# A change to a kernel

A Trainium2 kernel in raw Bass. Each change is traced through the code before it is run; then its result is given, and at the end why.

## The inputs

From the reference program:

~~~python
D_MODEL = 1024
BATCH = 1
SEQ = 1024
DEPTH = 2
DEC_BATCH = 8
DEC_SEQ = 4
PAST_LEN = 2048
PAGE_SIZE = 128
N_A = DEPTH // 2
N_B = DEPTH - N_A
POOL_WINDOWS = (2, 4, 8, 16)
N_POOL_GROUPS = len(POOL_WINDOWS)
W_A = 2 * D_MODEL
GW = W_A // N_POOL_GROUPS
POOL_BUF = max(POOL_WINDOWS) - 1
HEAD_DIM = 64
N_HEADS = D_MODEL // HEAD_DIM
W_B = N_HEADS * HEAD_DIM
Q_BLOCK = 128
EPS = 1e-6
NEG = -1e30
F_BIAS_CENTER = 3.0
kernel_name = 'yoco_pool_forgetting_attention_step'
_drawn_inputs = setup_inputs
def setup_inputs(seed: int = 0) -> dict:
    key = jax.random.key(seed)
    ks = jax.random.split(key, 24)
    f32 = jnp.float32
    n_pages = PAST_LEN // PAGE_SIZE
    n_used = DEC_BATCH * n_pages
    n_phys = n_used + n_used // 4
    nrm = lambda k, s, sc: jax.random.normal(k, s, f32) * sc
    page_table = jax.random.permutation(ks[0], n_phys)[:n_used].reshape(DEC_BATCH, n_pages).astype(jnp.int32)
    kv_w = jnp.concatenate([
        nrm(ks[1], (D_MODEL, 2 * W_B), D_MODEL ** -0.5),
        nrm(ks[2], (D_MODEL, N_HEADS), 0.1 * D_MODEL ** -0.5)], axis=1)
    return {
        'x_prompt': nrm(ks[3], (BATCH, SEQ, D_MODEL), 1.0),
        'x_sample': nrm(ks[4], (DEC_BATCH, DEC_SEQ, D_MODEL), 1.0),
        'state_pool': nrm(ks[5], (N_A, DEC_BATCH, POOL_BUF, W_A), 1.0),
        'cache_k': nrm(ks[6], (n_phys, PAGE_SIZE, N_HEADS, HEAD_DIM), 1.0),
        'cache_v': nrm(ks[7], (n_phys, PAGE_SIZE, N_HEADS, HEAD_DIM), 1.0),
        'cache_logf': jax.nn.log_sigmoid(F_BIAS_CENTER + nrm(ks[8], (n_phys, PAGE_SIZE, N_HEADS), 0.5)),
        'page_table': page_table,
        'c_prompt': nrm(ks[9], (BATCH, D_MODEL), 1.0),
        'c_sample': nrm(ks[10], (DEC_BATCH, D_MODEL), 1.0),
        'ada_w': nrm(ks[11], (DEPTH, D_MODEL, 3 * D_MODEL), 0.5 * D_MODEL ** -0.5),
        'ada_b': nrm(ks[12], (DEPTH, 3 * D_MODEL), 0.02),
        'pre_g': 1.0 + nrm(ks[13], (DEPTH, D_MODEL), 0.05),
        'post_g': 1.0 + nrm(ks[14], (DEPTH, D_MODEL), 0.05),
        'a_in_w': nrm(ks[15], (N_A, D_MODEL, 2 * W_A), D_MODEL ** -0.5),
        'a_grp_w': nrm(ks[16], (N_A, N_POOL_GROUPS, GW, GW), GW ** -0.5),
        'a_scale': 1.0 + nrm(ks[17], (N_A, W_A), 0.1),
        'a_out_w': nrm(ks[18], (N_A, W_A, D_MODEL), W_A ** -0.5),
        'kv_g': 1.0 + nrm(ks[19], (D_MODEL,), 0.05),
        'kv_w': kv_w,
        'f_b': F_BIAS_CENTER + nrm(ks[20], (N_HEADS,), 0.5),
        'b_in_w': nrm(ks[21], (N_B, D_MODEL, 2 * W_B), D_MODEL ** -0.5),
        'b_out_w': nrm(ks[22], (N_B, W_B, D_MODEL), W_B ** -0.5),
    }
def setup_inputs(seed=0):
    import zlib
    import numpy as np
    out = dict(_drawn_inputs(seed))
    spreads = {}
    factors = {'cache_logf': 3.233, 'post_g': 2.787}
    for name, (base, spread) in spreads.items():
        noise = np.random.default_rng([zlib.crc32(name.encode()), seed]).standard_normal(out[name].shape)
        drawn = base * np.exp(spread * noise) if base else spread * noise
        out[name] = __import__('jax').numpy.asarray(drawn.astype(out[name].dtype))
    for name, factor in factors.items():
        out[name] = (out[name] * factor).astype(out[name].dtype)
    return out
~~~

## The kernel

This version passes the check below. Parts that the changes do not touch are left out, as marked.

~~~python
from contextlib import ExitStack
import concourse.bass as bass
from concourse import mybir
ALU = mybir.AluOpType
ACT = mybir.ActivationFunctionType
AX_X = mybir.AxisListType.X
F32 = mybir.dt.float32
F32R = mybir.dt.float32r
I32 = mybir.dt.int32
P = 128
D = 1024
KD = D // P
SEQ = 1024
QB = SEQ // P
NB = 8
NT = 4
NS = NB * NT
# ... lines 18 to 30 left out
NH = 16
HD = 64
NP = NH // 2
PAGE = 128
NPG = 16
PAST = NPG * PAGE
NR = NH * NT
# ... lines 38 to 45 left out
QUAD = 32
# ... lines 47 to 104 left out
def build(nc, x_prompt, x_sample, state_pool, cache_k, cache_v, cache_logf, page_table, c_prompt,
# ... lines 106 to 125 left out
    def sem(name):
        stage_sems.append(nc.alloc_semaphore(name))
        return stage_sems[-1]
# ... lines 129 to 136 left out
    def scratch(name, shape):
        return nc.dram_tensor(name, shape, F32, kind="Internal").ap()
# ... lines 139 to 145 left out
    negF_d = scratch("negF_d", (NH, SEQ))
    G_d = scratch("G_d", (NB * NH, PAST + NS))
# ... lines 148 to 157 left out
    def w_tiles(mat, k0, kt, n0, n):
        return mat[k0 * P:(k0 + kt) * P, n0:n0 + n].rearrange("(k p) n -> p k n", p=P)
# ... lines 160 to 166 left out
    Ftok = keep.take("Ftok", [P, QB, NH])
    lf_s = keep.take("lf_s", [NS, NH])
# ... lines 169 to 176 left out
    LF_at = top - NPG * NB * NH * 4
    upper = Arena(LF_at)
    LF = upper.take("LF", [P, NPG, NB * NH])
# ... lines 180 to 198 left out
    def b_t(ap):
        return ap[:, :, 1:NCOND].unsqueeze(3).broadcast_to([P, KD, NB, NT])
    class NormedTranspose:
# ... lines 202 to 213 left out
        def parts(self, lo, hi):
            nt = len(self.targets)
            for n in range(lo, hi):
                g, k = self.rounds[n]
                for i, (k0, A, B) in enumerate(self.targets):
                    yield n * nt + i, k0, A, B, g, k, n
# ... lines 220 to 239 left out
        def act(self, act, lo=0, hi=None):
            for m, k0, A, B, g, k, n in self.parts(lo, len(self.rounds) if hi is None else hi):
# ... lines 242 to 248 left out
        def pool(self, pool, lo=0, hi=None):
            for m, k0, A, B, g, k, n in self.parts(lo, len(self.rounds) if hi is None else hi):
                if m % 2:
                    self.low_part(pool, m, k0, g, k)
        def dve(self, dve, link, lo=0, hi=None):
            tmp, hi = self.tmp, len(self.rounds) if hi is None else hi
            every = [(k0, g, k) for _, k0, _, _, g, k, _ in self.parts(0, len(self.rounds))]
            for m, k0, A, B, g, k, n in self.parts(lo, hi):
# ... lines 257 to 260 left out
                if B is not None:
                    ins = dve.tensor_scalar(t, src, A[:, k, 0:1], B[:, k, 0:1], ALU.mult, ALU.add)
# ... lines 263 to 276 left out
            for k0, A, B in self.targets:
# ... lines 278 to 280 left out
                for k in range(KD):
                    if B is not None:
                        bc = A[:, k, 1:NCOND].unsqueeze(2).broadcast_to([P, NB, NT])
# ... lines 284 to 287 left out
                if B is not None:
                    for k in range(KD):
                        bc = B[:, k, 1:NCOND].unsqueeze(2).broadcast_to([P, NB, NT])
# ... lines 291 to 295 left out
    def stage_entry():
# ... lines 297 to 308 left out
        scT = a.take("scT", [P, KD, QUAD])
# ... lines 310 to 323 left out
        ada.append(Arena(actL_at + (KD + GT) * SLOT).take("ada2", [P, 4 * BANK]))
# ... lines 325 to 330 left out
        for r, (n, k) in enumerate(items):
            count[r % 3] += 64 if k == KD else 32 if n == 1 else 16
            landings.append(count[r % 3])
        PH = KD
        jobs, kinds = [], []
        for gr in range(NG):
            c0 = gr * GT * P
            for i in range(GT):
                jobs.append(w_tiles(a_in_w[0], 0, KD, c0 + i * P, P))
                kinds.append(("u", gr, i))
            for i0 in range(0, GT, 2):
                for i in (i0, i0 + 1):
                    jobs.append(w_tiles(a_in_w[0], 0, KD, W_A + c0 + i * P, P))
                    kinds.append(("z", gr, i))
                for i in (i0, i0 + 1):
                    jobs.append(w_tiles(a_grp_w[0, gr], 0, GT, i * P, P))
                    kinds.append(("m", gr, i))
# ... lines 348 to 369 left out
        with nc.Block() as block:
            @block.sync
            def _(sp):
                def condition(r):
# ... lines 374 to 383 left out
                    if k == KD:
                        for q, (l, c) in enumerate(COLS[n]):
                            sp.dma_start(buf[q * QUAD:q * QUAD + NCOND, 0:BANK],
                                         ada_b[l:l + 1, c:c + BANK].broadcast_to([NCOND, BANK])).then_inc(landed, 16)
# ... lines 388 to 433 left out
            def _(pe):
                def condition(r):
                    n, k = items[r]
                    pe.wait_ge(s_ad[r % 3], landings[r])
                    for q in range(4):
                        mm = pe.matmul(ps[q * QUAD:(q + 1) * QUAD, 4 if n == 0 else 6, :], scT[:, k, :],
# ... lines 440 to 530 left out
            def _(act):
# ... lines 532 to 573 left out
                for n, (kind, gr, i) in enumerate(kinds):
                    j = gr * GT + i
                    A = acc[n % 2]
                    if kind == "m":
                        late_g.append(j)
                        continue
                    act.wait_ge(w["used"], n + 1)
                    if kind == "u":
# ... lines 582 to 592 left out
                        late_u.append(j)
# ... lines 594 to 601 left out
                    if gr == 1 and kind == "z" and i == GT - 1:
                        act.wait_ge(s_mrow, 2)
                        r = 2 * KD + 1
                        for q, (l, c) in enumerate(COLS[1]):
                            act.dma_start(gate_d[l, :, c - 2 * D:c - 2 * D + BANK],
                                          ada[r % 3][q * QUAD:q * QUAD + NCOND, 0:BANK]).then_inc(s_gates, 16)
# ... lines 608 to 614 left out
            def _(dve):
# ... lines 616 to 621 left out
                def modulation(n, l):
# ... lines 623 to 625 left out
                    for q in range(2):
                        k = slice(4 * q, 4 * q + 4)
                        ins = dve.scalar_tensor_tensor(
                            out=modA[:, l, k, :], in0=m[:, 2 + q, :, 0:NCOND], scalar=1.0,
                            in1=preg[:, l, k].unsqueeze(2).broadcast_to([P, 4, NCOND]), op0=ALU.add, op1=ALU.mult)
# ... lines 631 to 738 left out
    class GroupTranspose:
        def __init__(self, tag, targets, tmp):
# ... lines 741 to 744 left out
            for m in range(len(TOKEN_GROUPS) * KD * len(targets)):
                e = m % 2 if m >= (len(TOKEN_GROUPS) - 1) * KD * len(targets) else 0
                count[e] += 1
                self.lower.append((e, count[e]))
        def parts(self, g):
            nt = len(self.targets)
            for k in range(KD):
                for i, (k0, A, B) in enumerate(self.targets):
                    yield (g * KD + k) * nt + i, k0 + k, A, B, k
# ... lines 754 to 773 left out
        def act(self, act, g):
            n = self.cols(g).stop - self.cols(g).start
            for m, slot, A, B, k in self.parts(g):
# ... lines 777 to 783 left out
        def pool(self, pool, g):
            for m, slot, A, B, k in self.parts(g):
                if self.lower[m][0] == 1:
                    self.low_part(pool, g, m, slot)
        def dve(self, dve, g):
            c = self.cols(g)
            n, late = c.stop - c.start, []
            for m, slot, A, B, k in self.parts(g):
# ... lines 792 to 796 left out
                if B is not None:
                    ins = dve.tensor_scalar(t, src, A[:, k, 0:1], B[:, k, 0:1], ALU.mult, ALU.add)
# ... lines 799 to 801 left out
                if self.lower[m][0] == 0:
                    late.append((m, slot))
# ... lines 804 to 807 left out
        def dve_sample(self, dve, link):
# ... lines 809 to 816 left out
            for k0, A, B in self.targets:
                hi, lo = (x[:, k0:k0 + KD, SEQ:T] for x in (actH, actL))
                for k in range(KD):
                    if B is not None:
                        bc = A[:, k, 1:NCOND].unsqueeze(2).broadcast_to([P, NB, NT])
# ... lines 822 to 825 left out
                if B is not None:
                    for k in range(KD):
                        bc = B[:, k, 1:NCOND].unsqueeze(2).broadcast_to([P, NB, NT])
# ... lines 829 to 832 left out
    def stage_token_out(layer, mat, nk, load, x_src, targets):
# ... lines 834 to 857 left out
        with nc.Block() as block:
            @block.sync
            def _(sp):
                for g, tiles in enumerate(TOKEN_GROUPS):
                    for k in range(nk):
# ... lines 863 to 867 left out
                        if g == 0 and k == 4:
                            sp.dma_start(G[:, 0, :], gate_d[layer, 0:1, :].broadcast_to([P, D])).then_inc(s_g, 16)
                            sp.dma_start(postg[:, :], post_g[layer:layer + 1, :].broadcast_to([P, D])).then_inc(s_g, 16)
                            for b in range(NB):
                                sp.dma_start(G[b * NT:(b + 1) * NT, 1, :],
                                             gate_d[layer, 1 + b:2 + b, :].broadcast_to([NT, D])).then_inc(s_gs, 16)
# ... lines 874 to 1011 left out
    def stage_projections():
# ... lines 1013 to 1016 left out
        fx = a.take("fx", [NH, T])
        fe = a.take("fe", [NH, T])
        lfT = a.take("lfT", [NH, T])
        F = a.take("F", [NH, SEQ])
        fb = a.take("fb", [NH, 1])
        lrow = a.take("lrow", [P, TT, NH])
        kinds = [("k", p) for p in range(NP)] + [(x, p) for x in "vqz" for p in range(NP)]
        kinds.insert(2, ("f", 0))
        W = NH * HD
        col = {"k": (kv_w, 0), "v": (kv_w, W), "f": (kv_w, 2 * W), "q": (b_in_w[0], 0), "z": (b_in_w[0], W)}
        jobs = [w_tiles(col[x][0], 0, KD, col[x][1] + p * P, NH if x == "f" else P) for x, p in kinds]
# ... lines 1028 to 1051 left out
        with nc.Block() as block:
            @block.sync
            def _(sp):
# ... lines 1055 to 1059 left out
                for j, src in enumerate(jobs):
                    stream_weight(sp, w, j, src)
                    for t in range(4 * j, min(4 * j + 4, NB * NPG)):
                        sp.reg_load(reg, pt[0:1, t:t + 1])
                        page = bass.ds(sp.snap(reg, min_val=0, max_val=n_phys - 1), 1)
                        sp.dma_start(LF[:, t % NPG, t // NPG * NH:(t // NPG + 1) * NH],
# ... lines 1066 to 1071 left out
            def _(pe):
# ... lines 1073 to 1088 left out
                for i in range(TT):
                    r = rows_of(i)
                    mm = pe.transpose(ps[0:r, 0, i * NH:(i + 1) * NH], lfT[:, i * P:i * P + r], ident[0:NH, 0:NH])
                for i in range(QB):
                    mm = pe.transpose(ps[:, 0, (TT + i) * NH:(TT + i + 1) * NH], F[:, i * P:(i + 1) * P],
                                      ident[0:NH, 0:NH])
# ... lines 1095 to 1135 left out
            def _(dve):
                split_first_low(dve, w, jobs[0])
                dve.memset(F[:, :], 1.0).then_inc(s_ones, 1)
                for n, x in enumerate(kinds):
                    if x[0] == "f":
                        dve.wait_ge(w["used"], n + 1)
                        dve.wait_ge(s_fb, 16)
                        dve.tensor_scalar(as_thirds(fx[:, :]), acc[n % 2][0:NH, :, 0:CH], fb[:, 0:1], None,
# ... lines 1144 to 1160 left out
                link(dve, dve.tensor_copy(lrow[:, 0:QB, :], ps[:, 0, 0:QB * NH].rearrange("p (i h) -> p i h", h=NH)))
                link(dve, dve.tensor_copy(lf_s[:, :], ps[0:NS, 0, QB * NH:TT * NH]))
                link(dve, dve.tensor_copy(Ftok[:, :, :], ps[:, 0, TT * NH:(TT + QB) * NH].rearrange(
                    "p (i h) -> p i h", h=NH)))
                dve.tensor_copy(lrow[0:NS, QB, :], lf_s[:, :]).then_inc(s_lrow, 1)
    def stage_attention():
        a = Arena(act_at)
        HG, QUAD = 4, 32
        GC = D // HG
        KG = 4
        NBLK = QB + 1
        KT_at = a.at
        KT = a.take("KT", [P, 2, NP, KG * P])
        KT_end = a.at
        qT = a.take("qT", [P, 2, SEQ])
        kT = a.take("kT", [P, 2, SEQ])
        zT = a.take("zT", [P, 2, SEQ])
        Vt = a.take("Vt", [P, 2, QB, P])
        nF = a.take("nF", [P, 2, 2, SEQ])
        Sb = a.take("Sb", [P, 2, 2, NBLK * P])
        PT = a.take("PT", [P, 2, 2, BANK])
        nmax = a.take("nmax", [P, 2, 2, 2])
        rsum = a.take("rsum", [P, 2, 2, 2])
        rinv = a.take("rinv", [P, 2, 2, 2])
        diag = a.take("diag", [P, 2, 2, 2, P])
        ones = a.take("ones64", [P, HD])
        q_s = a.take("q_s", [P, NP, NS])
        k_s = a.take("k_s", [P, NP, NS])
        z_s = a.take("z_s", [P, NP, NS])
        v_s = a.take("v_s", [NS, D])
        qblk = a.take("qblk", [P, NP, NB, QUAD])
        Sd = a.take("Sd", [P, 2, PAST + NS])
        PTd = a.take("PTd", [P, NPG, HG, QUAD])
        PTn = a.take("PTn", [NS, HG * QUAD])
        O_sb = a.take("O_sb", [P, GC])
        B = a.take("B", [P, 2, PAST + NS])
        nmask = a.take("nmask", [P, 2 * NS - NT])
        pmax = a.take("pmax", [P, 2, 8])
        dstat = a.take("dstat", [P, 2, 4])
        ogp = a.take("ogp", [P, 2, SEQ])
        ogs = a.take("ogs", [P, NP, NS])
        assert a.at <= K_at, a.at - K_at
        a = Arena(K_at)
        K = a.take("K", [P, KR, D])
        V = a.take("V", [P, VR, D])
        b = Arena(KT_at + NP * KG * P * 4)
        X = b.take("X", [NS, NB, NH])
        bm = b.take("bm", [NS, NB, NH])
        tsel = b.take("tsel", [NS, NT])
        one = b.take("one", [P, 1])
        mpre = b.take("mpre", [P, P // NT, 2 * NS - NT])
        assert b.at <= KT_end
        LT, G = B[:, 0, 0:PAST + NT], B[:, 1, :]
        UN = NPG
        PAGES = NB * NPG
        V0 = UN + 6
        STEPS = PAGES + V0 + 1
        RN = NP * QB // 2
        LONG, SHORT = 0, 1
        G_NS, G_PTD, G_PTN, G_OS = 0, (4, 7, 8, 9), 5, 6
        NGR = NPG // KG
        def blocks(R):
            p, i = R // 4, R % 4
            return p, (QB - 1 - i, i)
        def chunk(R, c):
            p, (iL, iS) = blocks(R)
            if c < 2:
                return iL, 4 * c, (4 if c == 0 else iL - 3), 4 * c * P
            return iS, 0, iS + 1, (iL + 1) * P
        def row(R, u):
            p, i = blocks(R)
            return slice(0, (i[0] + 1) * P) if u == LONG else slice((i[0] + 1) * P, NBLK * P)
        def side_work(s):
            g, r = s % UN, s // UN - 1
            if r < 0:
                return None
            if g == G_NS and r < NB:
                return "score", r, 0
            if g in G_PTD and r < NB:
                return "probs", r, G_PTD.index(g)
            if g == G_PTN and r < NB:
                return "new", r, 0
            if g == G_OS and 1 <= r <= NB:
                return "sample", r - 1, 0
            return None
        s_set = sem("s_set")
        s_qk = [sem(f"s_qk{i}") for i in range(2)]
        s_Vt = [sem(f"s_Vt{i}") for i in range(2)]
        s_z = [sem(f"s_z{i}") for i in range(2)]
        s_nF = [sem(f"s_nF{i}") for i in range(2)]
        s_K = [sem(f"s_K{i}") for i in range(KR)]
# ... lines 1252 to 1258 stand in the diff
        s_Kt, s_Ka, s_Kd, s_sc, s_rowe = (sem(n) for n in ("s_Kt", "s_Ka", "s_Kd", "s_sc", "s_rowe"))
        s_ogd = [sem(f"s_ogd{i}") for i in range(2)]
        s_dmax, s_dexp, s_dinv = sem("s_dmax"), sem("s_dexp"), sem("s_dinv")
        s_pv, s_osb = sem("s_pv"), sem("s_osb")
        s_side, s_side_read = sem("s_side"), sem("s_side_read")
        link, plink = chainer("dve_chain5"), chainer("pool_chain5")
        k_rows, v_rows = cache_k.rearrange("g k h d -> g k (h d)"), cache_v.rearrange("g k h d -> g k (h d)")
        sides_before = [sum(side_work(x) is not None for x in range(s)) for s in range(STEPS + 1)]
        loads = []
        for t in range(PAGES):
            loads.append((t - KR + 0.3, "K", t))
            loads.append((t + V0 - VR - 0.4, "V", t))
# ... lines 1271 to 1278 stand in the diff
            def _(sp):
                def query_load(p, what):
                    i = p % 2
                    if p >= 2:
                        sp.wait_ge(s_S, 12 * (p - 1))
                    src, dst = (qT_d, qT) if what == "q" else (kT_d, kT)
                    sp.dma_start(dst[:, i], src[p, :, 0:SEQ]).then_inc(s_qk[i], 16)
                def forget_load(p, h):
                    i = p % 2
                    if p >= 2:
                        sp.wait_ge(s_bias, 24 * (p - 1))
                    sp.dma_start(nF[:, i, h], negF_d[2 * p + h:2 * p + h + 1, :].broadcast_to([P, SEQ])).then_inc(
                        s_nF[i], 16)
                def gate_load(p):
                    i = p % 2
                    if p >= 2:
                        sp.wait_ge(s_gate, 4 * (p - 1))
                    sp.dma_start(zT[:, i], zT_d[p, :, 0:SEQ]).then_inc(s_z[i], 16)
                def value_load(p):
                    i = p % 2
                    if p >= 2:
                        sp.wait_ge(s_O, 12 * (p - 1))
                    sp.dma_start(Vt[:, i], vp[:, :, p * P:(p + 1) * P]).then_inc(s_Vt[i], 16)
                sp.dma_start(q_s[:, :, :], qT_d[:, :, SEQ:T].rearrange("k p n -> p k n")).then_inc(s_set, 16)
                sp.dma_start(k_s[:, :, :], kT_d[:, :, SEQ:T].rearrange("k p n -> p k n")).then_inc(s_set, 16)
                sp.dma_start(z_s[:, :, :], zT_d[:, :, SEQ:T].rearrange("k p n -> p k n")).then_inc(s_set, 16)
                sp.dma_start(v_s[:, :], vs).then_inc(s_set, 16)
                reg = sp.alloc_register("page5")
# ... lines 1307 to 1322 stand in the diff
                forget_load(0, 1)
                gate_load(0)
                value_load(0)
                for _, what, t in loads:
                    if what in ("q", "k"):
                        query_load(t, what)
                    elif what in ("nF0", "nF1"):
                        forget_load(t, int(what[-1]))
                    elif what == "z":
                        gate_load(t)
                    elif what == "Vt":
                        value_load(t)
                    elif what == "B":
                        bias_load(t)
                    elif what == "K":
                        if t >= KR:
                            sp.wait_ge(s_Kt, t - KR + 1)
                        sp.dma_start(K[:, t % KR], k_rows[page(t)].rearrange("a k n -> (a k) n")).then_inc(
                            s_K[t % KR], 16)
                    else:
                        if t == 0:
                            sp.wait_ge(s_lT5, 1)
                        if t >= VR:
                            sp.wait_ge(s_pv, t - VR + 1)
                        sp.dma_start(V[:, t % VR], v_rows[page(t)].rearrange("a k n -> (a k) n")).then_inc(
                            s_V[t % VR], 16)
            @block.gpsimd
            def _(pool):
                pool.memset(qblk[:, :, :, :], 0.0).then_inc(s_ones, 1)
                pool.memset(B[:, 0, :], 0.0).then_inc(s_ones, 1)
                pool.memset(bm[:, :, :], 1.0).then_inc(s_ones, 1)
                pool.memset(one[:, :], 1.0).then_inc(s_ones, 1)
                pool.memset(mpre[:, :, :], 1.0).then_inc(s_ones, 1)
                pool.memset(ones[:, :], 1.0).then_inc(s_ones, 1)
                pool.wait_ge(s_ones, 6)
                v = bm[:, :, :]
                plink(pool, pool.affine_select(out=v, in_=v, compare_op=ALU.is_ge, fill=0.0, base=0,
                                               pattern=[[-NT, NB], [0, NH]], channel_multiplier=1))
                pool.affine_select(out=v, in_=v, compare_op=ALU.is_ge, fill=0.0, base=NT - 1,
                                   pattern=[[NT, NB], [0, NH]], channel_multiplier=-1).then_inc(s_c, 1)
                v, n = mpre[:, :, :], 2 * NS - NT
                plink(pool, pool.affine_select(out=v, in_=v, compare_op=ALU.is_ge, fill=0.0, base=NS - NT,
                                               pattern=[[-NT, P // NT], [-1, n]], channel_multiplier=1))
                plink(pool, pool.affine_select(out=v, in_=v, compare_op=ALU.is_ge, fill=0.0, base=NT - 1,
                                               pattern=[[NT, P // NT], [0, n]], channel_multiplier=-1))
                pool.affine_select(out=v, in_=v, compare_op=ALU.is_ge, fill=0.0, base=-(NS - NT),
                                   pattern=[[0, P // NT], [1, n]], channel_multiplier=0).then_inc(s_c, 1)
                def mask(R, u):
                    at = row(R, u)
                    pool.wait_ge(s_bias, 6 * R + (4 if u == LONG else 6))
                    blk = Sb[:, R % 2, :, at.stop - P:at.stop]
                    pool.affine_select(out=blk, in_=blk, compare_op=ALU.is_ge, fill=NEG, base=0,
                                       pattern=[[0, 2], [-1, P]], channel_multiplier=1).then_inc(s_mask, 1)
                def reciprocals(R, u):
                    pool.wait_ge(s_rinv, 2 * R + u + 1)
                    if R >= 2 and u == LONG:
                        pool.wait_ge(s_norm, R - 1)
                    for h in range(2):
                        pool.tensor_scalar(diag[:, R % 2, u, h, :], ident[:, :], rinv[:, R % 2, u, h:h + 1], None,
                                           ALU.mult).then_inc(s_diag, 1)
                mask(0, LONG)
                mask(0, SHORT)
                mask(1, LONG)
                reciprocals(0, LONG)
                for R in range(RN):
                    reciprocals(R, SHORT)
                    if R + 1 < RN:
                        mask(R + 1, SHORT)
                        reciprocals(R + 1, LONG)
                    if R + 2 < RN:
                        mask(R + 2, LONG)
            @block.tensor
            def _(pe):
                for g in range(NPG):
                    mm = pe.transpose(ps[:, g // 4, g % 4 * P:(g % 4 + 1) * P], LF[:, g, :], ident[:, :])
                mm.then_inc(s_lT5, 1)
                pe.wait_ge(s_X, 2)
                pe.matmul(ps[:, 4, 0:NT], X[:, :, :].rearrange("p b h -> p (b h)"), tsel[:, :],
                          start=True, stop=True).then_inc(s_newf, 1)
                def scores(R, c):
# ... lines 1403 to 1454 left out
                def page_scores(j):
                    bq = j // NGR
                    pe.wait_ge(s_Ka, KG * (j + 1))
                    pe.wait_ge(s_Kd, KG * (j + 1))
                    if j:
                        pe.wait_ge(s_rowe, j)
                    for c in range(NP // HG):
                        for q in range(HG):
                            k = q * (NP // HG) + c
                            mm = pe.matmul(ps[q * QUAD:(q + 1) * QUAD, 3, :], qblk[:, k, bq, :], KT[:, j % 2, k, :],
                                           start=c == 0, stop=c == NP // HG - 1)
                    mm.then_inc(s_sc, 1)
                def page_values(t):
                    bq, g = t // NPG, t % NPG
                    out = ps[:, 4, bq % 2 * GC:(bq % 2 + 1) * GC]
                    if g == 0:
                        pe.wait_ge(s_side_read, sides_before[UN * (bq + 1) + G_PTN] + 1)
                        if bq:
                            pe.wait_ge(s_osb, bq)
                        for q in range(HG):
                            pe.matmul(out[q * QUAD:(q + 1) * QUAD], PTn[:, q * QUAD:(q + 1) * QUAD],
                                      v_s[:, q * GC:(q + 1) * GC], start=True, stop=False)
                    if g % KG == 0:
                        pe.wait_ge(s_side_read, sides_before[UN * (bq + 1) + G_PTD[g // KG]] + 1)
                    pe.wait_ge(s_V[t % VR], 16 * (t // VR + 1))
                    for q in range(HG):
                        mm = pe.matmul(out[q * QUAD:(q + 1) * QUAD], PTd[:, g, q, :], V[:, t % VR, q * GC:(q + 1) * GC],
                                       start=False, stop=(g == NPG - 1))
                    mm.then_inc(s_pv, 1)
                def side(s, what, r, part):
                    pe.wait_ge(s_Ka, min(s + 1, PAGES))
                    if s >= PAGES:
                        pe.wait_ge(s_side_read, sides_before[s])
                    if what == "score":
                        for c in range(NP // HG):
                            for q in range(HG):
                                k = q * (NP // HG) + c
                                mm = pe.matmul(ps[q * QUAD:(q + 1) * QUAD, 6, 0:NS], qblk[:, k, r, :], k_s[:, k, :],
                                               start=c == 0, stop=c == NP // HG - 1)
# ... lines 1494 to 1497 left out
                    elif what == "new":
                        mm = pe.transpose(ps[0:NS, 6, 0:P], Sd[:, r % 2, PAST:PAST + NS], ident[:, :])
                    else:
                        pe.wait_ge(s_dexp, r + 1)
                        for g in range(KG):
                            at = (KG * part + g) * P
# ... lines 1504 to 1508 left out
                pe.wait_ge(s_qst, 4)
                pe.wait_ge(s_set, 64)
                pe.wait_ge(s_ones, 6)
                for s in range(STEPS):
                    R, k = s // 4, s % 4
                    if s < PAGES:
                        if sides_before[s]:
                            pe.wait_ge(s_side_read, sides_before[s])
# ... lines 1517 to 1523 left out
                    if V0 <= s < V0 + PAGES:
# ... lines 1525 to 1527 left out
                    if 0 < s <= PAGES and s % KG == 0:
                        page_scores(s // KG - 1)
# ... lines 1530 to 1536 left out
            def _(act):
                act.wait_ge(s_lT5, 1)
                act.wait_ge(s_c, 1)
                act.copy(LT[:, 0:PAST].rearrange("p (b n) -> p b n", b=4), ps[:, 0:4, :]).then_inc(s_LT, 1)
                act.wait_ge(s_newf, 1)
                act.copy(LT[:, PAST:PAST + NT], ps[:, 4, 0:NT]).then_inc(s_LT, 1)
                act.wait_ge(s_G, 1)
                act.dma_start(G_d, G[:, :]).then_inc(s_Gd, 16)
# ... lines 1545 to 1557 left out
                for s in range(STEPS):
                    R, k = s // 4, s % 4
                    r, work = s // UN - 1, side_work(s)
                    if s < PAGES:
                        act.wait_ge(s_Kt, s + 1)
                        if s >= 2 * KG:
                            act.wait_ge(s_sc, s // KG - 1)
                        act.copy(KT[:, s // KG % 2, 0:4, s % KG * P:(s % KG + 1) * P],
                                 ps[:, 6, :].rearrange("p (c n) -> p c n", c=4)).then_inc(s_Ka, 1)
                    if R < RN and k < 3:
                        probs_out(R, k, 0)
                    if work and work[0] == "probs":
                        act.wait_ge(s_side, sides_before[s] + 1)
                        h = KG * work[2]
                        act.copy(PTd[:, h:h + KG, :, :],
                                 ps[:, 6, :].rearrange("p (g q r) -> p g q r", g=KG, q=HG)).then_inc(s_side_read, 1)
                    if work and work[0] == "new":
                        act.wait_ge(s_side, sides_before[s] + 1)
                        act.copy(PTn[:, :], ps[0:NS, 6, 0:P]).then_inc(s_side_read, 1)
                    if R + 1 < RN and k in (1, 2):
                        exps(R + 1, LONG, k - 1)
                    if R < RN and k < 3:
                        probs_out(R, k, 1)
                    if R + 1 < RN and k == 3:
                        exps(R + 1, SHORT, 0)
                        exps(R + 1, SHORT, 1)
                    if s >= V0 and (s - V0) % NPG == NPG - 1:
                        bv = (s - V0) // NPG
                        if bv < NB:
                            act.wait_ge(s_pv, NPG * (bv + 1))
                            act.wait_ge(s_dinv, bv + 1)
                            if bv:
                                act.wait_ge(s_side, sides_before[UN * (bv + 1) + G_OS] + 1)
                            act.activation(O_sb[:, :], ps[:, 4, bv % 2 * GC:(bv % 2 + 1) * GC], ACT.Copy,
                                           scale=dstat[:, bv % 2, 2:3]).then_inc(s_osb, 1)
                    if 0 <= r < NB and s % UN == 2:
                        st = dstat[:, r % 2]
                        act.wait_ge(s_dmax, r + 1)
                        act.activation(Sd[:, r % 2, :], Sd[:, r % 2, :], ACT.Exp, bias=st[:, 0:1],
                                       accum_out=st[:, 1:2]).then_inc(s_dexp, 1)
                    if 0 <= r < NP and s % UN == 2:
                        act.wait_ge(s_gate, 4 * (r + 1))
                        act.dma_start(og_d[r, :, 0:SEQ], ogp[:, r % 2]).then_inc(s_ogd[r % 2], 16)
                act.wait_ge(s_side_read, sides_before[STEPS])
                act.dma_start(og_d[:, :, SEQ:T].rearrange("k p n -> p k n"), ogs[:, :, :]).then_inc(s_ogd[0], 16)
                act.wait_ge(s_ogd[0], 16 * (NP // 2 + 1))
                act.wait_ge(s_ogd[1], 16 * (NP // 2))
            @block.vector
            def _(dve):
                dve.wait_ge(s_c, 1)
                dve.tensor_tensor(X[:, :, :], bm[:, :, :], lf_s[:, :].unsqueeze(1).broadcast_to([NS, NB, NH]),
                                  ALU.mult).then_inc(s_X, 1)
                dve.tensor_reduce(tsel[:, :], ident[0:NS, 0:NS].rearrange("p (b t) -> p t b", t=NT), AX_X,
                                  ALU.add).then_inc(s_X, 1)
                def logits(R, c):
                    i, b0, w, at = chunk(R, c)
                    p = R // 4
                    dve.wait_ge(s_S, 3 * R + c + 1)
                    if R >= 2 and c != 1:
                        dve.wait_ge(s_PT, 6 * (R - 2) + (4 if c == 0 else 6))
                    if R % 4 == 0 and c == 0:
                        dve.wait_ge(s_nF[p % 2], 32 * (p // 2 + 1))
                    for h in range(2):
                        dve.scalar_tensor_tensor(out=Sb[:, R % 2, h, at:at + w * P],
                                                 in0=nF[:, p % 2, h, b0 * P:(b0 + w) * P],
                                                 scalar=Ftok[:, i, 2 * p + h:2 * p + h + 1], in1=ps[:, h, 0:w * P],
                                                 op0=ALU.add, op1=ALU.add).then_inc(s_bias, 1)
                def row_max(R, u):
                    dve.wait_ge(s_mask, 2 * R + u + 1)
                    dve.tensor_reduce(nmax[:, R % 2, u, :], Sb[:, R % 2, :, row(R, u)], AX_X, ALU.max,
                                      negate=True).then_inc(s_max, 1)
                def invert(R, u):
                    dve.wait_ge(s_exp, 4 * R + 2 * u + 2)
                    dve.reciprocal(rinv[:, R % 2, u, :], rsum[:, R % 2, u, :]).then_inc(s_rinv, 1)
                def gate(R):
                    p, i = R // 4, R % 4
                    dve.wait_ge(s_O, 3 * R + 3)
                    dve.wait_ge(s_norm, R + 1)
                    if i == 0:
                        dve.wait_ge(s_z[p % 2], 16 * (p // 2 + 1))
                        if p >= 2:
                            dve.wait_ge(s_ogd[p % 2], 16 * (p // 2))
                    at = slice(i, QB - i, QB - 1 - 2 * i)
                    og, z = (x[:, p % 2].rearrange("p (i n) -> p i n", n=P)[:, at, :] for x in (ogp, zT))
                    o, inv = (ps[:, 5, x * P:(x + 2) * P].rearrange("p (i n) -> p i n", n=P) for x in (0, 2))
                    link(dve, dve.tensor_tensor(z, inv, z, ALU.mult))
                    dve.tensor_tensor(og, o, z, ALU.mult).then_inc(s_gate, 1)
# ... lines 1645 to 1652 stand in the diff
                    dve.tensor_tensor(Sd[:, bq % 2, at], ps[:, 3, :], B[:, bq % 2, at], ALU.add).then_inc(s_rowe, 1)
                    dve.wait_ge(s_rowe, j + 1)
                    link(dve, dve.tensor_reduce(pmax[:, bq % 2, g:g + 1], Sd[:, bq % 2, at], AX_X, ALU.max))
                def new_rows(bq):
                    new = slice(PAST, PAST + NS)
                    dve.tensor_tensor(Sd[:, bq % 2, new], ps[:, 6, 0:NS], B[:, bq % 2, new], ALU.add).then_inc(s_side_read, 1)
                    dve.wait_ge(s_side_read, sides_before[UN * (bq + 1)] + 1)
                    link(dve, dve.tensor_tensor(Sd[:, bq % 2, new], Sd[:, bq % 2, new],
                                                nmask[:, NS - NT - NT * bq:2 * NS - NT - NT * bq], ALU.add))
                    link(dve, dve.tensor_reduce(pmax[:, bq % 2, NGR:NGR + 1], Sd[:, bq % 2, new], AX_X, ALU.max))
                dve.wait_ge(s_LT, 2)
                n = PAST + NT
                link(dve, dve.tensor_tensor_scan(LT[:, :], one[:, 0:1].broadcast_to([P, n]), LT[:, :], 0.0,
                                                 op0=ALU.mult, op1=ALU.add))
                dve.tensor_scalar(G[:, 0:PAST], LT[:, 0:PAST], LT[:, n - 1:n], -1.0, ALU.subtract, ALU.mult)
                dve.tensor_scalar(G[:, PAST:PAST + NS].rearrange("p (b t) -> p b t", b=NB),
                                  LT[:, PAST:n].unsqueeze(1).broadcast_to([P, NB, NT]), LT[:, n - 1:n], -1.0,
                                  ALU.subtract, ALU.mult).then_inc(s_G, 1)
                for c in range(3):
                    logits(0, c)
                    if c:
                        row_max(0, c - 1)
                logits(1, 0)
                logits(1, 1)
                dve.wait_ge(s_set, 64)
                for h in range(2):
                    for c in range(2):
                        r, at = slice(h * HD, (h + 1) * HD), (2 * c + h) * NT
                        dve.tensor_copy(qblk[r, c::2, :, at:at + NT],
                                        q_s[r, c::2, :].rearrange("p k (b t) -> p k b t", t=NT)).then_inc(s_qst, 1)
                dve.wait_ge(s_c, 2)
                link(dve, dve.tensor_reduce(nmask[:, :], mpre[:, :, :].rearrange("p h c -> p c h"), AX_X, ALU.add))
                link(dve, dve.tensor_scalar(nmask[:, :], nmask[:, :], 1.0, -NEG, ALU.subtract, ALU.mult))
                invert(0, LONG)
                for s in range(STEPS):
                    R, k = s // 4, s % 4
                    r, work = s // UN - 1, side_work(s)
                    if s < PAGES:
                        dve.wait_ge(s_Kt, s + 1)
                        if s >= 2 * KG:
                            dve.wait_ge(s_sc, s // KG - 1)
                        dve.tensor_copy(KT[:, s // KG % 2, 4:8, s % KG * P:(s % KG + 1) * P],
                                        ps[:, 7, :].rearrange("p (c n) -> p c n", c=4)).then_inc(s_Kd, 1)
                    if R < RN and k == 0:
                        invert(R, SHORT)
                        if R + 1 < RN:
                            row_max(R + 1, LONG)
                    if work:
                        what, n, part = work
                        if what == "score":
                            dve.wait_ge(s_side, sides_before[s] + 1)
                            new_rows(n)
                        elif what == "sample":
                            dve.wait_ge(s_side, sides_before[s] + 1)
                            o4 = ps[:, 6, 0:GC].rearrange("p (c q i t) -> p c q i t", c=2, q=HG, t=NT)
                            for c in range(2):
                                for h in range(2):
                                    rows, at = slice(h * HD, (h + 1) * HD), slice(n * NT, (n + 1) * NT)
                                    ins = dve.tensor_tensor(ogs[rows, c::2, at], o4[rows, c, :, 2 * c + h, :],
                                                            z_s[rows, c::2, at], ALU.mult)
                            ins.then_inc(s_side_read, 1)
                    if R + 1 < RN and k == 1:
                        logits(R + 1, 2)
                    if R + 2 < RN and k >= 2:
                        logits(R + 2, k - 2)
                    if s > KG and s % KG == 1 and s <= PAGES + 1:
                        page_rows(s // KG - 1)
                    if k == 0 and 0 < R <= RN:
                        gate(R - 1)
                    if R + 1 < RN and k == 2:
                        row_max(R + 1, SHORT)
                    if R + 1 < RN and k == 3:
                        invert(R + 1, LONG)
                    if 0 <= r < NB and s % UN == 1:
                        dve.tensor_reduce(dstat[:, r % 2, 0:1], pmax[:, r % 2, 0:NGR + 1], AX_X, ALU.max,
                                          negate=True).then_inc(s_dmax, 1)
                    if 0 <= r < NB and s % UN == 3:
                        dve.wait_ge(s_dexp, r + 1)
                        dve.reciprocal(dstat[:, r % 2, 2:3], dstat[:, r % 2, 1:2]).then_inc(s_dinv, 1)
    def stage_last():
# ... lines 1733 to 1763 left out
        with nc.Block() as block:
            @block.sync
            def _(sp):
# ... lines 1767 to 1772 left out
                sp.dma_start(G[:, 0, :], gate_d[1, 0:1, :].broadcast_to([P, D])).then_inc(s_g, 16)
                sp.dma_start(postg[:, :], post_g[1:2, :].broadcast_to([P, D])).then_inc(s_g, 16)
                for b in range(NB):
                    sp.dma_start(G[b * NT:(b + 1) * NT, 1, :], gate_d[1, 1 + b:2 + b, :].broadcast_to([NT, D])).then_inc(s_gs, 16)
# ... lines 1777 to 1799 left out
            def _(pe):
# ... lines 1801 to 1807 left out
                def sample_strips():
                    pe.wait_ge(s_samp, 16)
                    for i in range(KD // 4):
                        for c in range(2):
                            for q in range(4):
                                k = 4 * i + q
                                mm = pe.matmul(ps[q * QUAD:(q + 1) * QUAD, 2 * PART + c, :], samp[:, k, :],
# ... lines 1815 to 1911 left out
_OUTS = [(1, SEQ, D), (NB, NT, D), (1, 1, HIST, W_A), (1, NB, HIST, W_A), (1, SEQ, NH, HD), (1, SEQ, NH, HD),
         (1, SEQ, NH), (NB, NT, NH, HD), (NB, NT, NH, HD), (NB, NT, NH)]
def kernel(**inputs):
# ... lines 1915 to 1920 left out
    for name in _INS:
        a = _np.ascontiguousarray(inputs[name])
        arrays[f"in_{name}_dram"] = a
        args.append(nc.dram_tensor(f"in_{name}_dram", a.shape, _mybir.dt.from_np(a.dtype), kind="ExternalInput").ap())
    for i, shape in enumerate(_OUTS):
        args.append(nc.dram_tensor(f"out_{i}_dram", shape, _mybir.dt.float32, kind="ExternalOutput").ap())
# ... lines 1927 to 1929 left out
~~~

## The check

Each version is built for the chip and then run in the instruction-level simulator with its race detector on. The run must end, and the outputs must be finite and agree with the reference within bounds. A version can fail by a data race, a semaphore race, a deadlock, NaN or inf, wrong values, a read of memory that it has not written, or a refusal by the build. The simulator fills memory that was never written with NaN and refuses most reads of bytes that still belong to an earlier tile. The race detector takes semaphore waits and drains, with what follows from them, as order. Queue order serves between TensorE's matmuls and transposes, except in the row-tile case below; on another engine it does not order a compute instruction's write after an earlier compute instruction's read, whatever the distance. It also counts as data races, when nothing orders them, two engines on one PSUM bank and 32-partition quadrant, reads included; two matmuls from different row tiles of one tiling mode into one bank and quadrant; and two Pool instructions in which different Q7 cores both read or both write the same 16 partitions, the cores being counted from each operand's start partition. A wait on an engine's compute instruction covers its earlier compute instructions. Most reads of SBUF or PSUM bytes last written under another tensor's name are refused, padding included.

## Change 1, to the kernel above

~~~diff
--- before.py
+++ after.py
@@ -1252,7 +1252,7 @@
         s_V = [sem(f"s_V{i}") for i in range(VR)]
         s_c, s_ones = sem("s_cst5"), sem("s_ones5")
         s_lT5, s_LT, s_X, s_newf, s_G, s_Gd = (sem(n) for n in ("s_lT5", "s_LT", "s_X", "s_newf", "s_G", "s_Gd"))
-        s_qst, s_B = sem("s_qst"), [sem(f"s_B{i}") for i in range(2)]
+        s_qst, s_B = sem("s_qst"), [sem(f"s_B{i}") for i in range(4)]
         s_S, s_bias, s_mask, s_max, s_exp = (sem(n) for n in ("s_S", "s_bias", "s_mask", "s_max", "s_exp"))
         s_rinv, s_diag, s_norm = sem("s_rinv"), sem("s_diag"), sem("s_norm")
         s_PT, s_PTe, s_O, s_gate = (sem(n) for n in ("s_PT", "s_PTe", "s_O", "s_gate"))
@@ -1271,8 +1271,8 @@
         for p in range(1, NP):
             for n, what in enumerate(("q", "k", "nF0", "nF1", "Vt", "z")):
                 loads.append((UN * p - 20 + 2 * n, what, p))
-        for bq in range(NB):
-            loads.append((UN * bq - 8 if bq else 1.0, "B", bq))
+        for j in range(PAGES // KG):
+            loads.append((KG * j - 4.9 if j else 1.0, "B", j))
         loads.sort()
         with nc.Block() as block:
             @block.sync
@@ -1307,16 +1307,20 @@
                 def page(t):
                     sp.reg_load(reg, pt[0:1, t:t + 1])
                     return bass.ds(sp.snap(reg, min_val=0, max_val=n_phys - 1), 1)
-                def bias_load(bq):
-                    if bq < 2:
+                def bias_load(j):
+                    bq, g = j // NGR, j % NGR
+                    if j == 0:
                         sp.wait_ge(s_Gd, 16)
-                    else:
-                        sp.wait_ge(s_rowe, NGR * (bq - 1))
+                    if j >= NGR:
+                        sp.wait_ge(s_rowe, j - NGR + 1)
+                    if g == NGR - 1 and bq >= 2:
+                        sp.wait_ge(s_side_read, sides_before[UN * (bq - 1)] + 1)
+                    n0, n1 = KG * g * P, PAST + NS if g == NGR - 1 else KG * (g + 1) * P
                     for q in range(HG):
                         at = bq * NH + q * NH // HG
-                        sp.dma_start(B[q * QUAD:q * QUAD + NR // HG, bq % 2, :],
-                                     G_d[at:at + NH // HG, :].unsqueeze(1).broadcast_to([NH // HG, NT, PAST + NS])).then_inc(
-                            s_B[bq % 2], 16)
+                        sp.dma_start(B[q * QUAD:q * QUAD + NR // HG, bq % 2, n0:n1],
+                                     G_d[at:at + NH // HG, n0:n1].unsqueeze(1).broadcast_to([NH // HG, NT, n1 - n0])).then_inc(
+                            s_B[j % 4], 16)
                 query_load(0, "q")
                 query_load(0, "k")
                 forget_load(0, 0)
@@ -1645,8 +1649,8 @@
                 def page_rows(j):
                     bq, g = j // NGR, j % NGR
                     dve.wait_ge(s_sc, j + 1)
+                    dve.wait_ge(s_B[j % 4], 16 * HG * (j // 4 + 1))
                     if g == 0:
-                        dve.wait_ge(s_B[bq % 2], 16 * HG * (bq // 2 + 1))
                         if bq >= 2:
                             dve.wait_ge(s_side, sides_before[UN * (bq - 1) + G_PTD[-1]] + 1)
                     at = slice(KG * g * P, KG * (g + 1) * P)
~~~

### Trace

1. The diff, hunk by hunk.
- Hunk 1: `s_B` grows from two semaphores to four.
- Hunk 2: eight "B" entries (key `UN * bq - 8`, or 1.0 for bq 0) become 32 entries, one per page group j, with key `KG * j - 4.9`, or 1.0 for j 0. The list is still sorted.
- Hunk 3: `bias_load(j)` loads columns n0:n1 of B slot bq % 2 from `G_d`. It touches waits on `s_Gd`, `s_rowe` and `s_side_read`, and increments `s_B[j % 4]`.
- Hunk 4: `page_rows(j)` waits for `s_B[j % 4]` in every group, where it waited only at g == 0.

2. Semaphore arithmetic. Each load is HG = 4 DMAs of 16, so 64 per load. j = 0 brings `s_B[0]` to 64 and `page_rows(0)` waits for 64. j = 17 is the fifth load on `s_B[1]`, and the wait is 64 * (17 // 4 + 1) = 320. j = 31 is the eighth on `s_B[3]`, and the wait is 512. Can a later load fill an earlier count? Load j + 4 is issued after `sp.wait_ge(s_rowe, j + 1)`, and `page_rows(j)` increments `s_rowe` only behind its own `s_B` wait. The counts do not mix. The two extra semaphores are few against the 256 on the core, of which some are reserved; the total in use is not fully printed.

3. Shapes. For g = 0, n0:n1 = 0:512; g = 1, 512:1024; g = 2, 1024:1536; g = 3, 1536:2080, since PAST + NS = 2080. Together they cover the slot. Destination is 16 partitions by n1 - n0; source is [4, 4, n1 - n0] by a zero step of the token dimension. It has the form of the old access with fewer columns. Repeating a source is allowed, and no destination element is named twice.

4. Issue order on the sync queue after the sort. Keys: j = 0 has 1.0. j = 1 has 4 - 4.9 = -0.9. j = 2 has 3.1, j = 3 has 7.1, j = 4 has 11.1. So `bias_load(1)` is issued before `bias_load(0)`. Does anything hold it? Inside it, `if j == 0: sp.wait_ge(s_Gd, 16)` is skipped, `if j >= NGR` is skipped for 1 < 4, and g == NGR - 1 is false. The function waits for nothing.

5. Could an earlier entry of the queue give the order instead? The entries below -0.9 are K loads with t - KR + 0.3 < -0.9, so t < KR, which have no `s_Kt` wait. For p = 1 there are "q" at -4 and "k" at -2, and `query_load` waits only for p >= 2. Before the loop stand the set loads and the pair-0 loads, also without waits. V entries have key t + 21.6 - VR with VR not printed; even if one came earlier, its `s_lT5` wait is met by the LF transposes, long before G exists. Nothing printed connects the queue with `s_Gd` at that point.

6. What `bias_load(1)` then touches. It writes B[.., 0, 512:1024], and slot 0 is also LT. Pool runs `pool.memset(B[:, 0, :], 0.0)`, ACT copies `LT[:, 0:PAST]`, DVE scans LT and reads it for G. None is ordered against the DMA. Its source `G_d` columns 512:1024 are written by `act.dma_start(G_d, G[:, :])`, behind `act.wait_ge(s_G, 1)`, which follows the scan. So the same load also reads DRAM that the ACT DMA has yet to write. Both are conflicts on the same bytes with no wait between. In the old list bq 0 had 1.0 and bq 1 had 8, so the `s_Gd` wait was always first.

7. The removed wait at g == 0 covered the whole slot. Who reads the columns 2048:2080? `new_rows(bq)` does, from `B[:, bq % 2, new]`. It runs for side work "score" at s = 16(bq + 1). Those columns now come with j = 4bq + 3, whose wait stands in `page_rows(4bq + 3)`, run at s // 4 - 1 = 4bq + 3 with s % 4 == 1, so s = 16bq + 17. For bq = 0, `new_rows(0)` is at s = 16 and the `s_B[3]` wait at s = 17. By s = 16, DVE has passed `page_rows(2)` at s = 13, which waits for `s_B[2]` only. `dve.wait_ge(s_side, ...)` follows a PE matmul of qblk and k_s, which has no link with B. The DMA write of the new columns and this read are unordered, for every bq up to 7.

8. Could `s_B[2]` imply the g = 3 load? No. It is issued after g = 2 and DMAs on one queue are not ordered in completion. This is a second independent data race, though in time the g = 3 load usually lands early.

9. Reuse waits. For j = 4, slot 1 groups hold G, read by the `G_d` DMA; it is issued after `bias_load(0)` with its `s_Gd` wait. For j = 8, `s_rowe` >= 5 says `page_rows(4)`... B slot 0 group 0 was read by `page_rows(0)`, and 5 covers it. For j = 11, `s_side_read` >= sides_before[16] + 1 is the increment of `new_rows(0)`, which read the tail. That closes the write after read.

10. Deadlock. Load j has key 4j - 4.9 and waits on `page_rows(j - 4)`, run at s = 4j - 11, about six steps earlier. The tail wait for j = 11 refers to s = 16, and the key is 39.1. No cycle appears.

11. Weighing. The first fault met is `bias_load(1)` ahead of the `s_Gd` wait: its DMA collides with the memset and the LT copy on B slot 0 and with the `G_d` write, on every schedule. It could also surface as a read of unwritten `G_d` or as NaN, but the missing order is the root. The tail read in `new_rows` is a second race. The forecast is a data race.

Verdict before the run: it fails with a data race (chance of passing: 2 in 100).

### Result

The version failed with a data race.

~~~text
RaceCondition: Single-core race (core 0)
WRITE(B_11362) without proper synchronization with prior op WRITE(B_11362) which is Pool instruction #299, but this WRITE is only synchronized with Pool instructions through #297. The current op is SDMA packets on HWDGE queue of SP (qSPDynamicHW) engines 0,1,2,3 (#360 on engine 0).
Prior Instruction I-13930 :  PL Memset out=[dt.float32@B_11362_set:[[4160, 128], [1, 2080]]] mode=Const constant=0  update:S[s_ones5]++1
Current Instruction I-11406 :  SP DMACopy out=[dt.float32@B_11362_set+512:[[4160, 16], [1, 1], [1, 512]]] in=[dt.float32@G_d_set+512:[[2080, 4], [0, 4], [1, 512]]] queue=qSPDynamicHW mode=Copy oob_is_err=True cce_op=AluOpType.bypass single_packet=False ant_dge_precooked=False  update:S[s_B1]+=16
~~~

## Trying a fix

Steps 4 and 6 found it. The current DMACopy, offset 512 and `s_B1`, is `bias_load(1)`, and the prior write, Pool #299, is the 2080-column memset; the DMA is synchronized only through #297. Step 7's unordered tail read in `new_rows` is mended too.

~~~diff
--- before.py
+++ after.py
@@ -1273,5 +1273,5 @@
                 loads.append((UN * p - 20 + 2 * n, what, p))
         for j in range(PAGES // KG):
-            loads.append((KG * j - 4.9 if j else 1.0, "B", j))
+            loads.append((max(KG * j - 4.9, 1.0), "B", j))
         loads.sort()
         with nc.Block() as block:
@@ -1660,4 +1660,5 @@
                 def new_rows(bq):
                     new = slice(PAST, PAST + NS)
+                    dve.wait_ge(s_B[3], 16 * HG * (bq + 1))
                     dve.tensor_tensor(Sd[:, bq % 2, new], ps[:, 6, 0:NS], B[:, bq % 2, new], ALU.add).then_inc(s_side_read, 1)
                     dve.wait_ge(s_side_read, sides_before[UN * (bq + 1)] + 1)
~~~

Loads 0 and 1 now share key 1.0 and sort by j, so `s_Gd` is awaited before every B load. `new_rows(bq)` waits for load 4bq + 3, key 16bq + 7.1, before its read at step 16bq + 16. The next increment of `s_B[3]` needs `page_rows(4bq + 3)`, later on DVE, so the count stays clean and no cycle appears. Left-out lines remain the main risk. Chance of passing: 90 in 100.

The patched version passed the check.

The run confirms that the new key orders the loads; the wait in `new_rows` was not tested alone, and the patched version was not run on a chip. The key cures the fault. The wait likely only restates an order that holds already: "Step 7's unordered tail read" is likely false, since later K loads probably cover that load.

## Why change 1 failed

The deciding rule comes from the code: an engine's later DMAs inherit a wait only if they are issued after it. Before the change, bq 0 (key 1.0) preceded bq 1 (key 8), and under `if bq < 2` each waited itself. A chip would be exposed too: the early load can read `G_d` before it is stored, and write over LT (not run).

The trace in hindsight. The forecast was right, and steps 4 to 6 decided it. Step 7 is likely false in "The DMA write of the new columns and this read are unordered", and with it step 8 in "a second independent data race" and step 11 in "The tail read in `new_rows` is a second race". The likely closure: at s = 16 the side matmul waits for `s_Ka` 17, hence K page 16, which is issued after load j = 3 (key 7.1) if KR is below 9.2. For bq = 7 the last page, 127, must serve, which needs KR below 8.2. KR is left out, and so are the PE lines that would wait for the page on `s_K` and raise `s_Kt`. The Trainium skill's DMA page says that a semaphore increment lands after all earlier writes of its SDMA engine. The K load over 128 partitions uses all 16 engines, while the bias load in the message used only 0 to 3. Step 8 is right that `s_B[2]` does not imply the g = 3 load; what steps 7 and 8 overlook is that the semaphore of a K load issued later can. The wait that the patched version adds in `new_rows` is then a direct statement of that order.

To carry over. When one load is split into several and sorted by a computed key, list the first keys in order and check that the piece carrying the one-time wait is issued before every other piece that needs it and does not wait itself. Before calling a DMA unordered, check whether a later awaited DMA of the same queue covers its SDMA engines.
